# Transformer block with RWKV and gMLP mixing and a seven-product feed-forward

A Trainium2 kernel in Tile, and a series of changes to it. Each change is traced through the code, then its result is given.

The kernel normalizes the input and projects it. Generators that interleave RWKV, gMLP and modulation work then form the mixing output. Matrix operands are split into a high and a low float32r part, and TensorE adds three partial products in PSUM for each block. The feed-forward input is worked column by column from weight tiles in the five-slot pool `wp`, and `Put` stores blocks and block sums in `q_dram`. The output side runs `product` calls of `NH` = 11 trips, in which `bulk` issues weight and row loads and `pending` holds generators that finish rows step by step. Tile derives the ordering from the reads and writes of each tile, and `pin` and `keep_in_program_order` hold selected instructions to the written order.

## The inputs

The reference program's inputs, by name, type and shape:

~~~text
x: float32 [1, 1024, 1024]
c: float32 [1, 1024]
emb_ln_g: float32 [1024]
emb_ln_b: float32 [1024]
w_ada: float32 [1, 1024, 6144]
b_ada: float32 [1, 6144]
w_in: float32 [1, 1024, 2848]
mu_shift: float32 [1, 1824]
sg_ln_g: float32 [1, 512]
sg_ln_b: float32 [1, 512]
w_s: float32 [1, 4, 128, 128]
b_s: float32 [1, 4, 128]
w0: float32 [1, 512]
w_up: float32 [1, 64, 512]
a0: float32 [1, 512]
a_up: float32 [1, 64, 512]
g_up: float32 [1, 160, 512]
k_k: float32 [1, 512]
k_a: float32 [1, 512]
r_k: float32 [1, 8, 64]
lnx_g: float32 [1, 512]
lnx_b: float32 [1, 512]
w_out: float32 [1, 1024, 1024]
ln1_g: float32 [1, 1024]
ln1_b: float32 [1, 1024]
w_ffn_in: float32 [1, 1024, 5632]
w_ffn_out: float32 [1, 2816, 1024]
ln2_g: float32 [1, 1024]
ln2_b: float32 [1, 1024]
~~~

## The kernel

This version passes the check below. Parts that the changes do not touch are left out, as marked.

~~~python
import math
from contextlib import ExitStack
import concourse.bass as bass
import concourse.tile as tile
from concourse import mybir
from concourse.masks import make_identity
from concourse._compat import with_exitstack
F32 = mybir.dt.float32
F32R = mybir.dt.float32r
F16 = mybir.dt.float16
AF = mybir.ActivationFunctionType
ALU = mybir.AluOpType
PSUM = bass.MemoryType.PSUM
DRAM = bass.MemoryType.DRAM
P = 128
S = 1024
D = 1024
NK = D // P
MIX = 512
FFN = 2816
NF = FFN // P
NH = NF // 2
ALPHA = 2.0 ** 0.25
LN_EPS = 1e-5
GN_EPS = 64e-5
KAPPA = math.exp(-0.5)
C = 64
TS = 1024.0
LAG = 24
FILL = 1
FILL2 = 3.6
FILLP = 3.25
LAGL = 24
FILL3 = 3.6
PJ0 = 11
NZ = 7
MIXN = 3
FILLM = 6
WABUF = 4
XBUF = 14
NA = 1
NBB = 2
HRI = 1
WLV = (0,)
NM = 3
NSML = 3
HLG = 9
NCOL = 3
RLATE = 10
MODC = 0.5
GDEL = 7
# ... lines 52 to 55 left out
EB = 0
H2V = (0, 1, 2, 3, 7)
A1G = (0, 2)
OM = ()
OS = ()
OY = 4
OA = 2
KO = (0, 1, 2, 4, 5, 6, 3, 7)
MB = (3, 3, 3, 3)
MP = 8
SD0 = 8
W4, W5 = 7, 5
GELU_A = math.sqrt(2.0 / math.pi)
GELU_B = math.sqrt(0.044715)
@with_exitstack
def kernel_body(ctx, tc, inp, out, dbg=None):
    nc = tc.nc
    dbg = dbg or {}
    V, A, G, T = nc.vector, nc.scalar, nc.gpsimd, nc.tensor
    def dump(name, ap, fn=None):
        if name in dbg:
            d = dbg[name]
            nc.sync.dma_start(fn(d) if fn else d, ap)
    def f(ap):
        return ap.bitcast(F32)
    const = ctx.enter_context(tc.tile_pool(name="const", bufs=1))
    dram = ctx.enter_context(tc.tile_pool(name="dram", bufs=1, space=DRAM))
    wp = ctx.enter_context(tc.tile_pool(name="wp", bufs=5))
    psA = ctx.enter_context(tc.tile_pool(name="psA", bufs=3, space=PSUM))
    psR = ctx.enter_context(tc.tile_pool(name="psR", bufs=5, space=PSUM))
    def pmm(name):
        return psA.tile([P, 512], F32, tag="mm", name=name)
    def pst(name):
        return psR.tile([P, 512], F32, tag="rk", name=name)
    actx = ExitStack()
    ca = actx.enter_context(tc.tile_pool(name="ca", bufs=1))
    y_dram = dram.tile([D, S], F32, name="y_dram")
    x1_dram = dram.tile([S, D], F32, name="x1_dram")
    g_dram = dram.tile([MIX, S], F32, name="g_dram")
    v_dram = dram.tile([S, MIX], F32, name="v_dram")
    w_dram = dram.tile([P, 4, 2, P], F32, name="w_dram")
    gt_dram = dram.tile([16, P], F32, name="gt_dram")
    def cst(shape, name, pool=None, dt=F32):
        return (pool or const).tile(shape, dt, tag=name, name=name)
    ident = cst([P, P], "ident")
    make_identity(nc, ident)
    ones1 = cst([P, 1], "ones1")
    G.memset(ones1, 1.0)
# ... lines 104 to 107 left out
    with tc.using_default_side("right"):
        cst([P, 88], "gapr", ctx.enter_context(tc.tile_pool(name="gr", bufs=1)))
        hp = hctx.enter_context(tc.tile_pool(name="hp", bufs=1))
        agp = hctx.enter_context(tc.tile_pool(name="agp", bufs=1))
    hh = hp.tile([P, NK, S], F32R, tag="hh", name="hh")
    hl = hp.tile([P, NK, S], F32R, tag="hl", name="hl")
    ag, ab = (agp.tile([P, D], F32, tag=n, name=n) for n in ("ag", "ab"))
    ra = actx.enter_context(tc.tile_pool(name="ra", bufs=1))
# ... lines 116 to 119 left out
    lora = ra.tile([P, S], F32, tag="lora", name="lora")
    wup = ra.tile([P, MIX], F32, tag="wup", name="wup")
    rkv = actx.enter_context(tc.tile_pool(name="rkv", bufs=NZ))
    sctx = ExitStack()
    st = sctx.enter_context(tc.tile_pool(name="st", bufs=1))
    xs = []
    for t in range(8):
        x = st.tile([P, D], F32, tag="x", name=f"x{t}", bufs=XBUF)
        if t < 4:
            nc.sync.dma_start(x, inp["x"][0, t * P:(t + 1) * P, :])
        xs.append(x)
    stg = cst([P, P], "stg", st)
    V.memset(stg, 0.0)
    row = {}
    nrow = 0
    stg2 = cst([48, P], "stg2", st)
# ... lines 136 to 164 left out
    def cl(n, i=0, w=1):
        return cols[:, row[n] + i:row[n] + i + w]
# ... lines 167 to 172 left out
    def ln_stats(pool, src, n, eps, rstd, nmean, tag, pin=lambda i: i):
        st = pool.tile([P, n // 512, 6], F32, tag=tag + "st", name=tag + "st")
        for i in range(n // 512):
            pin(V.bn_stats(out=st[:, i, :], in_=src[:, i * 512:(i + 1) * 512]))
        mv = pool.tile([P, 2], F32, tag=tag + "mv", name=tag + "mv")
        pin(V.bn_aggr(out=mv, in_=st))
        ve = pool.tile([P, 1], F32, tag=tag + "ve", name=tag + "ve")
# ... lines 180 to 182 left out
    def wload(src, n):
        wr = wp.tile([P, NK, n], F32, tag="w", name="wr")
        nc.sync.dma_start(wr, src.rearrange("(k p) n -> p k n", p=P))
        return wr
    def wsplit(wr, eng=V, alloc=None):
        shape = [int(s) for s in wr.shape]
        alloc = alloc or (lambda name: wp.tile(shape, F32R, tag="w", name=name))
# ... lines 190 to 207 left out
    def drain(gen):
        while True:
            try:
                next(gen)
            except StopIteration as e:
                return e.value
    w_in = inp["w_in"][0]
    w_ada = inp["w_ada"][0]
    def ada(b, pool):
        acc = pool.tile([P, 1024], F32, tag="acc", name="acc", bufs=2)
        for k in range(NK):
            wa = pool.tile([P, 1024], F32, tag="wa", name="wa", bufs=WABUF)
# ... lines 220 to 239 left out
    with sctx:
        pc = pst("pc")
        T.transpose(pc[:, 0:8], stc, ident[0:8, 0:8])
        ct = st.tile([P, 8], F32, tag="ct", name="ct")
# ... lines 244 to 247 left out
        def hrs(hf):
# ... lines 249 to 251 left out
            hr[hf] = [st.tile([P, 2, 512], F32, tag="x", name=f"hr{hf}{k}", bufs=XBUF) for k in range(4)]
# ... lines 253 to 262 left out
        inx = lambda name: st.tile([P, NK, P], F32R, tag="x", name=name, bufs=XBUF)
# ... lines 264 to 282 left out
        wr = wp.tile([P, NK, 96], F32, tag="w", name="wr")
# ... lines 284 to 287 left out
        pfirst = [[None, None] for _ in range(3)]
        def some(i, hf, k0, k1):
            (wh, wl), m = wfirst[i]
            if k0 == 0:
                pfirst[i][hf] = (pst if i else pmm)("lo")
            cs, ps = slice(hf * 512, hf * 512 + 512), pfirst[i][hf][0:m, :]
            for k in range(k0, k1):
                T.matmul(ps, wh[:, k, 0:m], hh[:, k, cs], start=(k == 0), stop=False)
                T.matmul(ps, wh[:, k, 0:m], hl[:, k, cs], start=False, stop=False)
                T.matmul(ps, wl[:, k, 0:m], hh[:, k, cs], start=False, stop=(k == NK - 1))
        def makeh(b, hf, g=None, n0=0):
            for k in range(4 * b, 4 * b + 4):
                cs, hk = slice(hf * 512, hf * 512 + 512), hr[hf][k // 2][:, k % 2, :]
# ... lines 301 to 333 left out
        with masks:
# ... lines 335 to 347 left out
            LV = (1, 2, 4, 8, 16, 32)
# ... lines 349 to 386 left out
        def sx(shape, name, dt=F32):
            return st.tile(shape, dt, tag="x", name=name, bufs=XBUF)
# ... lines 389 to 394 left out
        def shift(pp, z0, z1, m, mi):
            mu, om = cl("mu", mi), omu[:, mi:mi + 1]
            bd = ra.tile([P, 1], F32, tag="bd", name="bd", bufs=2)
# ... lines 398 to 421 left out
        for q in range(4):
            for hf in range(2):
# ... lines 424 to 429 left out
                go = st.tile([P, 512], F32, tag="go", name="go", bufs=2)
                A.activation(go, pg, AF.Copy)
                nc.scalar.dma_start(g_dram[qs, ts], go)
        wsr = st.tile([P, 4, P], F32, tag="wsr", name="wsr")
# ... lines 434 to 436 left out
        wsT = st.tile([P, 4, P], F32, tag="wsT", name="wsT")
        cgd = st.tile([P, 4, P], F32, tag="cgd", name="cgd")
# ... lines 439 to 442 left out
        one2 = st.tile([P, P], F32, tag="one2", name="one2")
# ... lines 444 to 446 left out
        bsr = st.tile([P, 4, P], F32, tag="bsr", name="bsr")
# ... lines 448 to 456 left out
    rw = mctx.enter_context(tc.tile_pool(name="rw", bufs=1))
    T1, T2 = (rw.tile([P, 4, 2, P], F16, tag=n, name=n) for n in ("T1", "T2"))
    for tt in (T1, T2):
        G.memset(tt, 0.0)
    def rt(n, tag, name=None, shape=None, bufs=None, dt=F32):
        return rw.tile(shape or [P, n], dt, tag=tag, name=name or tag, bufs=bufs)
    def proj(q, res):
        for i, nm in enumerate("rkv"):
            c0 = 1024 + i * 512 + q * P
            pp = yield from mm_ws(wsplit(wload(w_in[:, c0:c0 + P], P)), hh, hl, P, pmm)
            z0 = rkv.tile([P, 512], F32, tag="z", name=f"{nm}{q}a")
            z1 = rkv.tile([P, 512], F32, tag="z", name=f"{nm}{q}b")
# ... lines 469 to 471 left out
    def bc(ap, n, w):
        return ap.unsqueeze(1).to_broadcast([P, n, w])
    def rwkv(q, hf, zr, zk, zv, carry):
        def rs(shape, tag, name=None, dt=F32, bufs=2):
            return rw.tile(shape, dt, tag=tag, name=name or tag, bufs=bufs)
# ... lines 477 to 526 left out
        AR = rs([P, 2, 8, C], "AR")
# ... lines 528 to 530 left out
        BK = rt(0, "BK", shape=[P, 4, 4, C])
# ... lines 532 to 539 left out
        def bonus():
            ps = pst("pb")
            T.matmul(ps, bo, rk, start=True, stop=True)
            V.tensor_tensor(out=bn, in0=ps, in1=v, op=ALU.mult)
# ... lines 544 to 547 left out
        AW = rt(0, "AW", shape=[P, 4, 2, P])
        SB = rs([P, 4, 2, 2, 3 * C], "SB")
        UV = rs([P, 4, 2, 2, C], "UV")
# ... lines 551 to 591 left out
        def each(fn):
            for t in range(4):
                for h in range(2):
                    for p in range(2):
                        fn(slice(p * 64, p * 64 + 64), t, h)
        def v8(ap):
            return ap.rearrange("p t h j -> p (t h) j")
        def ps4(ps):
            return ps.rearrange("p (t h j) -> p t h j", t=4, h=2)
        def v16(name):
            return rt(0, "zy", name, [P, 4, 2, C], 4, F16)
        def q16(name):
            return rt(0, "q16", name, [P, 4, 2, C], 2, F16)
        def mm8(ps, l, r, start=True, stop=True):
            o = ps4(ps)
            each(lambda pp, t, h: T.matmul(o[pp, t, h, :], l[pp, t, h, :], r[pp, t, h, :],
                                                     start=start, stop=stop))
            return ps.rearrange("p (x j) -> p x j", j=C)
        for e, (pp, _) in enumerate(half):
            A.activation(T1[pp, :, :, e * C:e * C + C], SB[pp, :, e, :, 0:C], AF.Copy)
        for e, (pp, _) in enumerate(half):
            V.tensor_tensor(out=T2[pp, :, :, e * C:e * C + C], in0=SB[pp, :, e, :, 0:C],
                            in1=T1[pp, :, :, e * C:e * C + C], op=ALU.subtract)
        def diag(fn):
            for t in range(4):
                for h in range(2):
                    fn(t, h)
        ps = pst("q1")
        o = ps4(ps)
        diag(lambda t, h: T.matmul(o[:, t, h, :], T1[:, t, h, :], i16, start=True, stop=True))
        yield
        Y = v16("Y")
        V.tensor_tensor(out=v8(Y), in0=ps.rearrange("p (x j) -> p x j", j=C), in1=bc(lm[1], 8, C), op=ALU.mult)
        G.tensor_tensor(out=v8(Y), in0=v8(Y), in1=bc(i16, 8, C), op=ALU.add)
        Z = v16("Z")
        for e, (pp, _) in enumerate(half):
            G.tensor_tensor(out=Z[pp], in0=T1[pp, :, :, e * C:e * C + C],
                            in1=lmT[pp].unsqueeze(1).unsqueeze(1).to_broadcast([C, 4, 2, C]), op=ALU.mult)
        G.tensor_tensor(out=v8(Z), in0=v8(Z), in1=bc(i16, 8, C), op=ALU.add)
        for m in LV[1:]:
            yield
            ps = pst("q")
            o = ps4(ps)
            diag(lambda t, h: T.matmul(o[:, t, h, :], T1[:, t, h, :], Y[:, t, h, :], start=True, stop=True))
            o = ps.rearrange("p (x j) -> p x j", j=C)
            Q = q16("Q")
# ... lines 638 to 641 left out
            V.tensor_tensor(out=v8(Yn), in0=o, in1=v8(Y), op=ALU.add)
            if m == LV[-1]:
                Ym = q16("Ym")
                V.tensor_tensor(out=v8(Ym), in0=v8(Yn), in1=bc(i16, 8, C), op=ALU.subtract)
            o = mm8(pst("z"), Q, Z)
            Zn = v16("Z")
            V.tensor_tensor(out=v8(Zn), in0=o, in1=v8(Z), op=ALU.add)
            Y, Z = Yn, Zn
# ... lines 650 to 652 left out
        def estep(t, h):
            T.matmul(o[:, t, h, :], T1[:, t, h, :], Y[:, t, h, :], start=True, stop=False)
            T.matmul(o[:, t, h, :], T2[:, t, h, :], Y[:, t, h, :], start=False, stop=True)
        diag(estep)
        E = q16("E")
# ... lines 658 to 662 left out
        W = q16("W")
# ... lines 664 to 667 left out
        def zstep(pp, t, h):
            T.matmul(o2[pp, t, h, :], E[pp, t, h, :], Z[pp, t, h, :], start=True, stop=False)
            T.matmul(o2[pp, t, h, :], E[pp, t, h, :], W[pp, t, h, :], start=False, stop=True)
        each(zstep)
        Z16 = Z
        Z = rt(0, "Zf", "Zf", [P, 4, 2, C])
# ... lines 674 to 684 left out
        AU = rt(0, "AU", shape=[P, 4, 2, C])
# ... lines 686 to 697 left out
        def c64(ps):
            return ps.rearrange("p (c j) -> p c j", j=C)
        G1 = rt(0, "G1", "G1", [P, 4, 2, C])
        RH = rt(0, "RH", "RH", [P, 4, 2, C])
# ... lines 702 to 712 left out
        def hstep(ps, lhs, rhs):
            o = c64(ps)
            for c in range(8):
                for h in range(2):
                    T.matmul(o[h * 64:h * 64 + 64, c, :], lhs(c // 2, c % 2, h), rhs(c // 2, c % 2, h), start=True, stop=True)
# ... lines 718 to 729 left out
        ST = rt(0, "ST", shape=[P, 9, C])
# ... lines 731 to 777 left out
    def gelu2(ps, dst):
        s = dst
        A.activation(s, ps, AF.Square, scale=GELU_B)
        V.scalar_tensor_tensor(out=s, in0=s, scalar=1.0, in1=ps, op0=ALU.add, op1=ALU.mult)
        A.activation(s, s, AF.Tanh, scale=GELU_A)
        V.scalar_tensor_tensor(out=dst, in0=s, scalar=1.0, in1=ps, op0=ALU.add, op1=ALU.mult)
    def projg(c0):
        res = []
        pp = yield from mm_ws(wsplit(wload(w_in[:, c0:c0 + P], P)), hh, hl, P, pmm)
        for ps in pp:
            z = gm.tile([P, 512], F32, tag="gz", name="gz", bufs=2)
# ... lines 789 to 791 left out
    def late(c0, tail, side=iter(())):
        run = None
        for g in range(4):
            gen, i, zz = projg(c0 + g * P), 0, None
            while True:
                try:
                    w = next(gen)
                except StopIteration as e:
                    zz = e.value
                    break
                yield w
                i += 1
                if g == 3 and i >= SD0 and i % 2 == 0:
                    w = next(side, None)
                    if w:
                        yield w
                if run and i >= GDEL and next(run, None) is not None:
                    yield 1
            if run:
                yield from run
            run = tail(g, zz)
        yield from run
    def gmlp_v():
        def tail(g, zz):
            for tp in range(2):
                ps = pst("vt")
                for t in range(4):
                    T.transpose(ps[:, t * P:(t + 1) * P], zz[tp][:, t * P:(t + 1) * P], ident)
                vs = gm.tile([P, 4, P], F32, tag="gs", name="vs", bufs=2)
                A.activation(vs, ps.rearrange("p (t d) -> p t d", t=4), AF.Copy)
                for t in range(4):
                    V.bn_stats(out=vst[:, 4 * tp + t, g, :], in_=vs[:, t, :])
                nc.sync.dma_start(v_dram[tp * 512:tp * 512 + 512, g * P:(g + 1) * P].rearrange("(t p) d -> p t d", p=P), vs)
                yield 1
        yield from late(512, tail)
        for t in range(8):
            V.bn_aggr(out=vmv[:, t, :], in_=vst[:, t, :, :])
# ... lines 829 to 831 left out
    def gmlp_u():
        def tail(g, zz):
            ws = gm.tile([P, 2, P], F32, tag="ws", name="ws")
            nc.sync.dma_start(ws, w_dram[:, g, :, :])
            for tp in range(2):
                vt = gm.tile([P, 4, P], F32, tag="gs", name="vt", bufs=2)
                nc.sync.dma_start(vt, v_dram[tp * 512:tp * 512 + 512, g * P:(g + 1) * P].rearrange("(t p) d -> p t d", p=P))
                for t in range(4):
                    i = 4 * tp + t
                    G.tensor_scalar(out=vt[:, t, :], in0=vt[:, t, :], scalar1=vrs[:, i:i + 1], scalar2=vnm[:, i:i + 1],
                                    op0=ALU.mult, op1=ALU.add)
# ... lines 843 to 848 left out
                so2 = so.rearrange("p t w -> p (t w)")
                G.tensor_tensor(out=so2, in0=so2, in1=zz[tp], op=ALU.mult)
                nc.sync.dma_start(y_dram[g * P:(g + 1) * P, tp * 512:tp * 512 + 512], so2)
                if g == 3 and tp:
                    skipfirst()
                yield 3
        yield from late(0, tail, out_a())
    def modrest():
        for j in range(16, 48, 4):
            acc = gm.tile([P, 512], F32, tag="acc", name="acc")
            for k in range(0, NK, 2):
                wa = wp.tile([P, 2, 512], F32, tag="w", name="wa2")
                nc.sync.dma_start(wa, w_ada[k * P:(k + 2) * P, j * P:(j + 4) * P].rearrange("(k p) n -> p k n", p=P))
                for i in range(2):
                    if k + i == 0:
                        V.tensor_scalar(out=acc, in0=wa[:, 0, :], scalar1=csl[:, 0:1], scalar2=None, op0=ALU.mult)
                    else:
                        V.scalar_tensor_tensor(out=acc, in0=wa[:, i, :], scalar=csl[:, k + i:k + i + 1], in1=acc,
                                               op0=ALU.mult, op1=ALU.add)
                yield MODC
            pm = pst("pm")
            for i in range(4):
                T.matmul(pm[:, i:i + 1], acc[:, i * P:(i + 1) * P], ones1, start=True, stop=True)
            V.tensor_tensor(out=modc[:, j:j + 4], in0=pm[:, 0:4], in1=bada[:, j:j + 4], op=ALU.add)
        V.scalar_tensor_tensor(out=s2c, in0=modc[:, 32:40], scalar=1.0, in1=cl("g1", 0, 8), op0=ALU.add, op1=ALU.mult)
        V.scalar_tensor_tensor(out=b2c, in0=modc[:, 32:40], scalar=1.0, in1=cl("b1", 0, 8), op0=ALU.add, op1=ALU.mult)
        V.tensor_tensor(out=b2c, in0=b2c, in1=modc[:, 24:32], op=ALU.add)
        for i, j in ((0, 16), (1, 40)):
            pg = pst("pg")
            T.transpose(pg[0:8, 0:P], modc[:, j:j + 8], ident)
            gr = wp.tile([8, P], F32, tag="w", name="gr")
            V.tensor_copy(gr, pg[0:8, 0:P])
            G.dma_start(gt_dram[i * 8:i * 8 + 8, :], gr)
    def outk(t, k):
        i = KO.index(k)
        o, c = i % 4 * 2, i // 4 * 512
        return t[:, o:o + 2, c:c + 512]
    def out_w(k):
        if not gt1:
            gt1.append(wp.tile([P, D], F32, tag="w", name="gt1"))
            nc.gpsimd.dma_start(gt1[0], gt_dram[0:8, :].rearrange("r w -> (r w)").unsqueeze(0).to_broadcast([P, D]))
        wr = wp.tile([P, D], F32, tag="w", name="wor")
        nc.sync.dma_start(wr, inp["w_out"][0, k * P:(k + 1) * P, :])
        V.tensor_tensor(out=wr, in0=wr, in1=gt1[0], op=ALU.mult)
        w2 = wr.rearrange("p (n w) -> p n w", n=2)
        A.activation(outk(hh, k), w2, AF.Copy)
        V.tensor_tensor(out=outk(hl, k), in0=w2, in1=f(outk(hh, k)), op=ALU.subtract)
    def out_a():
        for k in KO[0:4]:
            out_w(k)
            yield OA
        m0.append(mixout(0))
        next(m0[0])
    def out_b():
        for i, k in enumerate(KO[4:]):
            out_w(k)
            yield OY
            for _ in range(MB[i]):
                yield next(m0[0])
    def mixout(t, wide=None):
        tsl = slice(t * P, (t + 1) * P)
# ... lines 910 to 913 left out
        elif t > 3:
            yh, yl = (bl[0].tile([P, NK, P], F32R, tag=n, name=n) for n in ("yh", "yl"))
            ya, yr = (bl[0].tile([P, 4, P], F32, tag="yr", name="yr") for _ in range(2))
        else:
            ya, yr = (rkv.tile([P, 4, P], F32, tag="z", name="yr") for _ in range(2))
            yh, yl = ([rkv.tile([P, 4, P], F32R, tag="z", name=n) for _ in range(2)] for n in ("yh", "yl"))
        def rows(y, k0, k1):
            return y[:, k0:k1, :] if t > 3 else y[k0 // 4][:, k0 % 4:(k1 - 1) % 4 + 1, :]
        def part(k0, k1, yr):
            nc.sync.dma_start(yr, src[:, k0:k1, :])
            A.activation(rows(yh, k0, k1), yr, AF.Copy)
            V.tensor_tensor(out=rows(yl, k0, k1), in0=yr, in1=f(rows(yh, k0, k1)), op=ALU.subtract)
        if t:
            part(0, 4, ya)
# ... lines 928 to 933 left out
        for n, i in [(n, i) for kr in ((0, 4), (4, 6), (6, 7), (7, 8)) for n in range(2) for i in range(*kr)]:
            k = KO[i]
            if k == 3 and n == 0 and t == 0:
                part(3, 4, ya[:, 3:4, :])
            if k == NK - 1 and n == 0:
                part(NK - 1, NK, yr[:, 3:4, :])
                if t == 4:
                    yield 0
            ps = pss[n]
            T.matmul(ps, rows(yh, k, k + 1)[:, 0, :], outk(hh, k)[:, n, :], start=(i == 0), stop=False)
            T.matmul(ps, rows(yh, k, k + 1)[:, 0, :], outk(hl, k)[:, n, :], start=False, stop=False)
            T.matmul(ps, rows(yl, k, k + 1)[:, 0, :], outk(hh, k)[:, n, :], start=False, stop=(k == NK - 1))
            yield 3
        return pss
    bl, gt1, m0 = [], [], []
    early, x4 = [], []
    m4 = []
    rsa, nma = cst([P, 8], "rsa"), cst([P, 8], "nma")
    def rowload(dst, n):
        nc.sync.dma_start(dst, inp[n].unsqueeze(0).to_broadcast([P, D]))
    def skip(t, x, second):
        nc.sync.dma_start(x, inp["x"][0, t * P:(t + 1) * P, :])
        tc.keep_in_program_order(A.activation(x, x, AF.Identity, bias=nma[:, t:t + 1], scale=rsa[:, t:t + 1]))
        for n, e in ((0, G), (1, second)):
            ns = slice(n * 512, n * 512 + 512)
            tc.keep_in_program_order(e.tensor_tensor(out=x[:, ns], in0=x[:, ns], in1=ag[:, ns], op=ALU.mult))
            e.tensor_tensor(out=x[:, ns], in0=x[:, ns], in1=ab[:, ns], op=ALU.add)
    def norm1(pool, t, x, sk, mo, pin=lambda i: i, mid=()):
# ... lines 962 to 964 left out
        rr = pool.tile([P, 2], F32, tag="rr1", name="rr1")
        ln_stats(pool, x, D, LN_EPS, rr[:, 0:1], rr[:, 1:2], "b", pin)
        for fn in mid:
            fn()
        pin(A.activation(x, x, AF.Identity, bias=rr[:, 1:2], scale=rr[:, 0:1]))
        nc.sync.dma_start(x1_dram[t * P:(t + 1) * P, :], x)
    rowload(ag, "emb_ln_g")
    rowload(ab, "emb_ln_b")
# ... lines 973 to 975 left out
    def skipfirst():
        sb = rw.tile([P, 3, D], F32, tag="SB", name="rows", bufs=2)
        sk.extend([sb[:, 0, :], sb[:, 1, :], sb[:, 2, :]])
        skip(0, sk[0], G)
    def mixfirst():
        sk.append(rw.tile([P, D], F32, tag="AR", name="xAR", bufs=2))
        nxt = m0[0]
        for t in range(4):
            r = wp.tile([P, D], F32, tag="w", name="mr")
            if t == 3:
                x4.append(wp.tile([P, D], F32, tag="w", name="x4"))
# ... lines 987 to 1000 left out
        with tc.using_default_side("right"):
            bl.append(wctx.enter_context(tc.tile_pool(name="bl", bufs=1)))
# ... lines 1003 to 1015 left out
    def chain(*g):
        for x in g:
            yield from x
# ... lines 1019 to 1022 left out
        def __init__(self, *gens):
            self.gens = list(gens)
            self.got = 0
# ... lines 1026 to 1032 left out
        def rest(self):
            while self.gens:
                drain(self.gens.pop(0))
            self.got = 0
    def step(g):
        try:
            next(g)
            return True
        except StopIteration:
            return False
    drain(proj(0, z[0]))
    gmx = ExitStack()
    gm = gmx.enter_context(tc.tile_pool(name="gm", bufs=1))
    vst = gm.tile([P, 8, 4, 6], F32, tag="vst", name="vst")
    vmv = gm.tile([P, 8, 2], F32, tag="vmv", name="vmv")
    vrs, vnm = (gm.tile([P, 8], F32, tag=n, name=n) for n in ("vrs", "vnm"))
# ... lines 1049 to 1086 left out
    early_fo = fctx.enter_context(tc.tile_pool(name="pre", bufs=1)).tile([P, 2, 512], F32, tag="fo", name="fo")
    ap = fi.enter_context(tc.tile_pool(name="ap", bufs=1))
    w4 = fi.enter_context(tc.tile_pool(name="w4", bufs=W4))
    w5 = fi.enter_context(tc.tile_pool(name="w5", bufs=W5))
    sp = fi.enter_context(tc.tile_pool(name="sp", bufs=4))
    a1h, a1l = (ap.tile([P, NK, 512], F32R, tag=n, name=n) for n in ("a1h", "a1l"))
    q_dram = [[dram.tile([min(2, NH - k), P, 1024], F32, name=f"q{j}_{k}")
               for k in range(0, NH, 2)] for j in range(7)]
    pinned = []
    def pin(ins):
        return tc.keep_in_program_order(ins) if pinned else ins
    def pair4(name):
        return w4.tile([P, 2, 512], F32R, tag="w4", name=name)
    keep = tc.keep_in_program_order
    def w5t(name):
        return w5.tile([P, 2, 512], F32R, tag="w5", name=name)
# ... lines 1103 to 1108 left out
    def tmp(name):
        return ft.tile([P, 512], F32, tag="tmp", name=name, bufs=8)
    def tsub(o, a, b):
        return pin(V.tensor_tensor(out=o, in0=a, in1=b, op=ALU.subtract))
    def tsum(a, b, e):
        t = sp.tile([P, 4, P], F32, tag="ts", name="ts")
        pin(e.tensor_tensor(out=t, in0=a, in1=b, op=ALU.subtract))
        return t
    def part(j, o, src):
        sl = slice(j * P, (j + 1) * P)
        pin(A.activation(a2h[:, o:o + 4, sl], src, AF.Copy))
        yield
        pin(V.tensor_tensor(out=a2l[:, o:o + 4, sl], in0=src, in1=f(a2h)[:, o:o + 4, sl], op=ALU.subtract))
    def parts(o, src):
        for j in range(4):
            drain(part(j, o, src(j)))
# ... lines 1125 to 1129 left out
    class Col:
# ... lines 1131 to 1139 left out
        def load(self, o):
            return wload(w_fi[:, o + self.m * P:o + (self.m + 1) * P], P)
        def comb(self, src):
            return comb(src, "wc", self.pool.tile([P, 2, 512], F32R, tag="w5", name="wc") if self.pool else None)
# ... lines 1144 to 1150 left out
        def first(self, alloc=pmm, w=None):
            self.p1 = self.prod(alloc("p1"), w or comb(self.g0, "wc"), a1h, a1l, O1)
        def copy(self):
            pin(A.activation(self.b, self.p1, AF.Copy))
        def second(self, w=None):
            self.prod(self.p1, w or comb(self.g1, "wc"), a1h, a1l, O2, True)
        def silu(self):
            self.sg = tmp("sg")
            pin(A.activation(self.sg, self.p1, AF.Silu))
        def sums(self, e=None):
            wu = self.wu or self.load(FFN)
            self.u0, self.u1 = wu[:, 0:4, :], wu[:, 4:8, :]
            self.t1 = tsum(self.u0, self.g0, e)
            self.t2 = tsum(self.u1, self.t1, e)
        def sums2(self, e=None):
            self.t3 = tsum(self.u1, self.u0, e)
            self.t4 = tsum(self.g1, self.t2, e)
# ... lines 1168 to 1238 left out
        def value(self):
            self.f1 = tmp("u4")
            pin(A.activation(self.f1, self.b, AF.Copy))
            pin(V.tensor_tensor(out=self.f1, in0=self.e, in1=self.f1, op=ALU.add))
        def gate(self):
            pin(V.tensor_tensor(out=self.sg, in0=self.b, in1=self.sg, op=ALU.mult))
            self.f0 = self.sg
        def finish(self):
            u2 = self.u2
            pin(V.tensor_tensor(out=u2, in0=self.e, in1=u2, op=ALU.add))
            pin(A.activation(u2, u2, AF.Silu))
            pin(V.tensor_tensor(out=self.f1, in0=self.f1, in1=u2, op=ALU.mult))
    banks = []
    with ExitStack() as bctx:
        bp = bctx.enter_context(tc.tile_pool(name="bp", bufs=2))
        xs = x4 + [bp.tile([P, D], F32, tag="x", name="xb", bufs=3) for t in range(3)]
        ys = [[p.tile([P, NK, P], dt, tag=n, name="yw") for dt in (F32R, F32R, F32)]
# ... lines 1256 to 1260 left out
        s2 = [sp.tile([P, 4, P], F32, tag="s2", name="s2") for j in range(4)]
        def sums_a(j):
            r, r0 = raw[j + 4], raw[j]
            tsub(r0[:, 0:4, :], r0[:, 0:4, :], r[:, 0:4, :])
            tsub(s2[j], r[:, 4:8, :], r0[:, 0:4, :])
        def sums_b(j):
            r, r0 = raw[j + 4], raw[j]
            pin(V.tensor_tensor(out=r[:, 0:4, :], in0=r[:, 0:4, :], in1=r[:, 4:8, :], op=ALU.add))
            tsub(r0[:, 4:8, :], r0[:, 4:8, :], s2[j])
        def feat(t, x):
            p, n = (w4, "w4") if t < 5 else (w5, "w5")
            r = p.tile([P, NK, P], F32, tag=n, name="h2r")
# ... lines 1273 to 1288 left out
                def low():
                    tc.keep_in_program_order((G if t in A1G else V).tensor_tensor(
                        out=a1l[:, :, tsl], in0=r, in1=f(a1h)[:, :, tsl], op=ALU.subtract))
# ... lines 1292 to 1296 left out
        def steps(g, n):
            for _ in range(n):
                next(g)
# ... lines 1300 to 1329 left out
        with tc.using_default_side("right"):
            aq = fi.enter_context(tc.tile_pool(name="aq", bufs=1))
        a2h, a2l = (aq.tile([P, 20, 512], F32R, tag=n, name=n) for n in ("a2h", "a2l"))
# ... lines 1333 to 1335 left out
        def begin(c, w):
            c.first(w=w)
            T.matmul(c.b, a1h[:, 0, 0:P], a1h[:, 0, :], start=True, stop=True)
# ... lines 1339 to 1361 left out
    ft = fi.enter_context(tc.tile_pool(name="ft", bufs=1))
# ... lines 1363 to 1365 left out
    def split2(pool, tag, src, name, t=None):
        if t is None:
            t = pool.tile([P, 2, 512], F32R, tag=tag, name=name)
        pin(A.activation(t[:, 0, :], src, AF.Copy))
        pin(V.tensor_tensor(out=t[:, 1, :], in0=src, in1=f(t[:, 0, :]), op=ALU.subtract))
        return t
# ... lines 1372 to 1374 left out
    def hook():
        if tails and next(tails[0], True):
            tails.pop(0)
    class Put:
        def __init__(self, j, kk, t):
            self.j, self.kk, self.t = j, kk, t
            self.q = w5.tile([P, 2, 512], F32R, tag="w5", name="qp")
            pin(A.activation(self.q[:, 0, :], t, AF.Copy))
        def end(self):
            q = self.q
            pin(V.tensor_tensor(out=q[:, 1, :], in0=self.t, in1=f(q[:, 0, :]), op=ALU.subtract))
            nc.sync.dma_start(q_dram[self.j][self.kk // 2][self.kk % 2], f(q).rearrange("p i n -> p (i n)"))
    def lower(kk, lo):
        p = Put(QA11, kk, lo.f0)
        p.end()
        sub(lo.f0, lo.f0, lo.f1)
        p = Put(QS3, kk, lo.f0)
        yield
        p.end()
    def upper(kk, lo, c):
        a, b = Put(QA12, kk, c.f0), Put(QA22, kk, c.f1)
        a.end()
        b.end()
        pin(V.tensor_tensor(out=lo.f1, in0=lo.f1, in1=c.f1, op=ALU.add))
        sub(c.f1, c.f1, lo.f0)
        a, b = Put(QS1, kk, lo.f1), Put(QS2, kk, c.f1)
        yield
        a.end()
        b.end()
        sub(c.f0, c.f0, c.f1)
        a = Put(QS4, kk, c.f0)
        yield
        a.end()
    for i, m in enumerate(order):
        c = cs[i]
        def make(i=i):
            if 4 <= i + 2 < len(order):
                cs[i + 2] = Col(order[i + 2], True)
        if i:
            c.rest(cs[i - 1], cs[i + 1] if i + 1 < len(order) else None, make)
            while tails:
                hook()
        else:
            c.rest0(*cs[1:4])
        if i == len(order) - 4:
            nc.sync.dma_start(early_fo, w_fo[0:2 * P, 0:512].rearrange("(k p) n -> p k n", p=P))
        if i % 2 == 0:
            lo = c
            tails.append(lower(m % NH, lo))
        else:
            tails.append(upper(m % NH, lo, c))
    c.finish()
    while tails:
        hook()
    pinned.clear()
    def qload(t, j, kk, q):
        q.dma_start(f(t).rearrange("p i n -> p (i n)"), q_dram[j][kk // 2][kk % 2])
        return t
    def wtile(name, dt=F32R):
        return wp.tile([P, 2, 512], dt, tag="w", name=name)
    fps = [qload(wtile("fp"), QA11, i, nc.scalar) for i in range(5)]
    fi.close()
    with ExitStack() as octx:
        ob = octx.enter_context(tc.tile_pool(name="ob", bufs=1))
        B11 = ob.tile([P, NH, 512], F32, tag="b11", name="b11")
        ahead = [(fps[i], split2(ob, "s", early_fo[:, i, :], "ws", ob.tile([P, 2, 512], F32R, tag="s", name="ws", bufs=2)))
                 for i in range(2)]
        ring = octx.enter_context(tc.tile_pool(name="ring", bufs=4))
        nring = [0]
        def rtile(name):
            nring[0] += 1
            return (ring if nring[0] % 3 else ob).tile([P, 2, 512], F32R, tag="s", name=name, bufs=4 if nring[0] % 3 else 2)
        op = octx.enter_context(tc.tile_pool(name="op", bufs=1))
        R = [op.tile([P, D], F32, tag=f"r{t}", name=f"r{t}") for t in range(8)]
        gt2, lg, lb = (op.tile([P, D], F32, tag=n, name=n) for n in ("gt2", "lg", "lb"))
        s1, s5 = (op.tile([P, 4, 512], F32, tag=n, name=n) for n in ("s1", "s5"))
        cst([P, 752], "gapo", op)
        bw = octx.enter_context(tc.tile_pool(name="bw", bufs=1))
        B12, B21, B22 = (bw.tile([P, NH, 512], F32, tag=n, name=n) for n in ("b12", "b21", "b22"))
        half = lambda n: slice(n * 512, n * 512 + 512)
        def wfo(t, i, j, k0, k1, q=nc.scalar):
            q.dma_start(t[:, k0:k1, :], w_fo[(i * NH + k0) * P:(i * NH + k1) * P, half(j)]
                              .rearrange("(k p) n -> p k n", p=P))
        def stile(name):
            return bw.tile([P, 4, 512], F32, tag="s", name=name)
        st2 = op.tile([P, 8, 2, 6], F32, tag="st2", name="st2")
        pending = []
        bulk = []
        def b11(k):
            return early_fo[:, k, :] if k < 2 else B11[:, k, :]
        def product(q, w, pss, more=False, pre=None, tail=0, done=None, every=2, ahead=(), dq=nc.sync, now=False):
            last = []
            def mm(t, kk, fs, ws):
                ts = slice(t * P, (t + 1) * P)
                T.matmul(pss[t], fs[:, 0, ts], ws[:, 0, :], start=kk == 0 and not more, stop=False,
                         skip_group_check=more)
                T.matmul(pss[t], fs[:, 0, ts], ws[:, 1, :], start=False, stop=False, skip_group_check=more)
                T.matmul(pss[t], fs[:, 1, ts], ws[:, 0, :], start=False, stop=kk == NH - 1, skip_group_check=more)
            for kk in range(NH):
                if bulk:
                    for fn in bulk.pop(0):
                        fn()
                if pre:
                    pre(kk)
                for at, g in pending:
                    if kk >= at:
                        next(g, None)
                if kk < len(ahead):
                    fs, ws = ahead[kk]
                else:
                    fs = fps.pop(0) if fps else qload(wtile("fp") if kk < NH - tail + 5 else rtile("fp"), q, kk, dq)
                    if kk == NH - tail:
                        wt = [p.tile([P, 5, 2, 512], F32R, tag=n, name="wt") for p, n in ((ob, "b11"), (bw, "b12"))]
                    j = kk - NH + tail
                    ws = split2(ring, "s", w[:, kk, :], "ws", wt[j // 5][:, j % 5] if j >= 0 and tail else rtile("ws"))
                if kk >= NH - tail:
                    last.append((kk, fs, ws))
                    continue
                for t in range(4):
                    mm(t, kk, fs, ws)
            for at, g in pending:
                if at == 0 or tail:
                    drain(g)
            pending[:] = [(0, g) for at, g in pending if at and not tail]
            for t in range(4):
                for x in last:
                    mm(t, *x)
                g = done(t, pss[t])
                if tail:
                    drain(g)
                    continue
                if now:
                    next(g)
                pending.append((1 + every * t, g))
        psa = [pmm("fo") if t < 3 else pst("fo") for t in range(4)]
        psb = [pst("fo") for t in range(4)]
        def add(e, o, a, b, op=ALU.add):
            tc.keep_in_program_order(e.tensor_tensor(out=o, in0=a, in1=b, op=op))
        def norm2(t):
            r2 = R[t]
            mv = op.tile([P, 2], F32, tag="omv", name="omv", bufs=2)
            V.bn_aggr(out=mv, in_=st2[:, t, :, :])
            ve = op.tile([P, 1], F32, tag="ove", name="ove", bufs=2)
            V.tensor_scalar(out=ve, in0=mv[:, 1:2], scalar1=LN_EPS, scalar2=None, op0=ALU.add)
            rr = op.tile([P, 1], F32, tag="orr", name="orr", bufs=2)
            G.tensor_tensor(out=rr, in0=ve, in1=nhalf[:, 0:1], op=ALU.pow)
            for n in range(2):
                V.scalar_tensor_tensor(out=r2[:, half(n)], in0=r2[:, half(n)], scalar=mv[:, 0:1], in1=lg[:, half(n)],
                                       op0=ALU.subtract, op1=ALU.mult)
                yield
            for n in range(2):
                V.scalar_tensor_tensor(out=r2[:, half(n)], in0=r2[:, half(n)], scalar=rr, in1=lb[:, half(n)],
                                       op0=ALU.mult, op1=ALU.add)
                (G if t < 4 else nc.sync).dma_start(out[0, t * P:(t + 1) * P, half(n)], r2[:, half(n)])
                yield
        def stats(t, n):
            V.bn_stats(out=st2[:, t, n, :], in_=R[t][:, half(n)])
        def rows(*l):
            for dst, src in l:
                nc.scalar.dma_start(dst, src.unsqueeze(0).to_broadcast([P, D]))
        for k in range(2, NH, 2):
            wfo(B11, 0, 0, k, min(k + 2, NH), G)
        diff = lambda o, a, b, k: add(V, o[:, k, :], a[:, k, :], b[:, k, :], ALU.subtract)
        gab = stile("gab").rearrange("p (i a) n -> p i (a n)", i=2)
        u4 = stile("u4")
        def temp():
            return op.tile([P, 512], F32, tag="v", name="v", bufs=2)
        def gated(t, n, src, out=None):
            out = temp() if out is None else out
            add(V, out, src, gt2[:, half(n)], ALU.mult)
            yield
            add(V, R[t][:, half(n)], R[t][:, half(n)], out)
        def copied(dst):
            def done(t, ps):
                A.activation(dst[:, t, :], ps, AF.Copy)
                yield
            return done
        def row(t, i, j, k0, k1):
            return lambda: wfo(t, i, j, k0, min(k1, NH))
        def xrow(t):
            return lambda: nc.scalar.dma_start(R[t], x1_dram[t * P:(t + 1) * P, :])
        gain = lambda: rows((gab[:, 0, :], inp["ln1_g"][0]))
        bias = lambda: rows((gab[:, 1, :], inp["ln1_b"][0]))
        gate2 = lambda: rows((gt2, gt_dram[8:16, :].rearrange("r w -> (r w)")))
        b12, b21, b22 = ([row(t, i, j, k, k + 2) for k in range(0, NH, 2)] for t, i, j in ((B12, 0, 1), (B21, 1, 0), (B22, 1, 1)))
        at = {8: [b12[0]], 10: [b12[1]], 11: [xrow(0), gain], 12: [b12[2]], 13: [xrow(1), bias], 14: [b12[3]], 16: [b12[4]], 17: [b21[0]], 18: [b12[5], xrow(2)], 19: [b21[1]], 20: [b21[2], xrow(3)], 21: [b21[3]], 22: [b22[0]], 23: [b21[4]], 24: [b22[1]], 25: [b21[5], xrow(4)], 26: [b22[2]], 27: [b22[3]], 28: [b22[4], xrow(5)], 29: [b22[5]], 30: [gate2], 31: [xrow(6)], 33: [xrow(7)]}
        bulk += [at.get(k, []) for k in range(34)]
        def skip2(t):
            for i, op in ((0, ALU.mult), (1, ALU.add)):
                add(V, R[t], R[t], gab[:, i, :], op)
                yield
                yield
        def two(k, k0, o, a, b):
            for x in range(2 * (k - k0), min(2 * (k - k0) + 2, NH)):
                if x >= 0:
                    diff(o, a, b, x)
        del fps[0:2]
        product(QA11, B11, psa, ahead=ahead, dq=nc.scalar, done=copied(s1))
        def pre5(k):
            add(V, B11[:, k, :], B12[:, k, :], b11(k), ALU.subtract)
            if k == 4:
                A.activation(gab, gab, AF.Copy, scale=ALPHA)
            if k in (7, 9):
                pending.append((0, skip2(k // 2 - 3)))
        product(QS1, B11, psb, pre=pre5, done=copied(s5))
        def pre2(k):
            if k in (0, 2, 5, 9):
                pending.append((0, skip2(2 + (0, 2, 5, 9).index(k))))
            two(k, 5, B11, B22, B11)
        def done2(t, ps):
            yield from gated(t, 0, ps)
            yield
            stats(t, 0)
            yield
        product(QA12, B21, psa, True, pre=pre2, done=done2)
        def done6(t, ps):
# ... lines 1591 to 1593 left out
            x = s5[:, t, :]
            add(V, x, u, x, ALU.subtract)
            yield
            yield
            yield from gated(t + 4, 0, x, x)
            yield
        def pre6(k):
            diff(B12, B22, B12, k)
            if k in (3, 5):
                pending.append((0, skip2(6 + (k == 5))))
            if k == 6:
                rows((lg, inp["ln2_g"][0]), (lb, inp["ln2_b"][0]))
        product(QS2, B11, psb, True, pre=pre6, done=done6, now=True)
        def done3(t, ps):
            u = s1[:, t, :]
            add(V, u, ps, u)
            yield
            yield from gated(t, 1, u, u)
            yield
            stats(t, 1)
            yield
            yield from norm2(t)
            yield
        product(QS4, B22, psb, True, pre=lambda k: diff(B21, B21, B11, k), done=done3)
# ... lines 1618 to 1626 left out
        def done4(t, ps):
            drain(gated(t + 4, 0, ps))
            stats(t + 4, 0)
            yield from norm2(t + 4)
            yield
        product(QA22, B21, psa, True, tail=9, done=done4)
    fctx.close()
_INS = ['x', 'c', 'emb_ln_g', 'emb_ln_b', 'w_ada', 'b_ada', 'w_in', 'mu_shift', 'sg_ln_g', 'sg_ln_b', 'w_s', 'b_s',
        'w0', 'w_up', 'a0', 'a_up', 'g_up', 'k_k', 'k_a', 'r_k', 'lnx_g', 'lnx_b', 'w_out', 'ln1_g', 'ln1_b',
        'w_ffn_in', 'w_ffn_out', 'ln2_g', 'ln2_b']
_OUTS = [((1, 1024, 1024), 'float32')]
def kernel(**inputs):
# ... lines 1639 to 1645 left out
    for name in _INS:
        a = _np.ascontiguousarray(inputs[name])
        arrays[f"in_{name}_dram"] = a
        args[name] = nc.dram_tensor(f"in_{name}_dram", a.shape, _mybir.dt.from_np(a.dtype), kind="ExternalInput").ap()
    outs = []
    for i, (shape, dtype) in enumerate(_OUTS):
        dt = _mybir.dt.from_np(_np.dtype(dtype))
        outs.append(nc.dram_tensor(f"out_{i}_dram", shape, dt, kind="ExternalOutput").ap())
# ... lines 1654 to 1658 left out
~~~

## The check

Each version is built for the chip and then run in the instruction-level simulator with its race detector on. The run must end, and the outputs must be finite and agree with the reference within bounds. A version can fail by a data race (a PSUM bank conflict among them), a semaphore race, a deadlock, NaN or inf, wrong values, a read of memory that it has not written, or a refusal by the build. The simulator fills memory that was never written with NaN and refuses most reads of bytes that still belong to an earlier tile. Tile gives a tile its slot at its first write; tiles of one tag take their slots in the order in which the code first writes them, while other ready work may be reordered; a deadlock over slots is found when the kernel is built.

## Change 1, to the kernel above

This one passes the check and is taken as given; a later change starts from it.

~~~diff
--- before.py
+++ after.py
@@ -630,6 +630,8 @@
         G.tensor_tensor(out=v8(Z), in0=v8(Z), in1=bc(i16, 8, C), op=ALU.add)
         for m in LV[1:]:
             yield
+            if q == 3 and hf and m == LV[3]:
+                skipfirst()
             ps = pst("q")
             o = ps4(ps)
             diag(lambda t, h: T.matmul(o[:, t, h, :], T1[:, t, h, :], Y[:, t, h, :], start=True, stop=True))
@@ -849,8 +851,6 @@
                 so2 = so.rearrange("p t w -> p (t w)")
                 G.tensor_tensor(out=so2, in0=so2, in1=zz[tp], op=ALU.mult)
                 nc.sync.dma_start(y_dram[g * P:(g + 1) * P, tp * 512:tp * 512 + 512], so2)
-                if g == 3 and tp:
-                    skipfirst()
                 yield 3
         yield from late(0, tail, out_a())
     def modrest():
~~~

## Change 2, to the kernel above

~~~diff
--- before.py
+++ after.py
@@ -1405,6 +1405,12 @@
         a = Put(QS4, kk, c.f0)
         yield
         a.end()
+    def qload(t, j, kk, q):
+        q.dma_start(f(t).rearrange("p i n -> p (i n)"), q_dram[j][kk // 2][kk % 2])
+        return t
+    def wtile(name, dt=F32R):
+        return wp.tile([P, 2, 512], dt, tag="w", name=name)
+    fps = []
     for i, m in enumerate(order):
         c = cs[i]
         def make(i=i):
@@ -1423,16 +1429,12 @@
             tails.append(lower(m % NH, lo))
         else:
             tails.append(upper(m % NH, lo, c))
+        if i >= len(order) - 5:
+            fps.append(qload(wtile("fp"), QA11, len(fps), nc.scalar))
     c.finish()
     while tails:
         hook()
     pinned.clear()
-    def qload(t, j, kk, q):
-        q.dma_start(f(t).rearrange("p i n -> p (i n)"), q_dram[j][kk // 2][kk % 2])
-        return t
-    def wtile(name, dt=F32R):
-        return wp.tile([P, 2, 512], dt, tag="w", name=name)
-    fps = [qload(wtile("fp"), QA11, i, nc.scalar) for i in range(5)]
     fi.close()
     with ExitStack() as octx:
         ob = octx.enter_context(tc.tile_pool(name="ob", bufs=1))
@@ -1557,8 +1559,14 @@
         bias = lambda: rows((gab[:, 1, :], inp["ln1_b"][0]))
         gate2 = lambda: rows((gt2, gt_dram[8:16, :].rearrange("r w -> (r w)")))
         b12, b21, b22 = ([row(t, i, j, k, k + 2) for k in range(0, NH, 2)] for t, i, j in ((B12, 0, 1), (B21, 1, 0), (B22, 1, 1)))
-        at = {8: [b12[0]], 10: [b12[1]], 11: [xrow(0), gain], 12: [b12[2]], 13: [xrow(1), bias], 14: [b12[3]], 16: [b12[4]], 17: [b21[0]], 18: [b12[5], xrow(2)], 19: [b21[1]], 20: [b21[2], xrow(3)], 21: [b21[3]], 22: [b22[0]], 23: [b21[4]], 24: [b22[1]], 25: [b21[5], xrow(4)], 26: [b22[2]], 27: [b22[3]], 28: [b22[4], xrow(5)], 29: [b22[5]], 30: [gate2], 31: [xrow(6)], 33: [xrow(7)]}
-        bulk += [at.get(k, []) for k in range(34)]
+        at = {}
+        for k, fns in ((8, b12[0:1]), (10, b12[1:2]), (12, b12[2:3]), (13, [gain]), (14, b12[3:4]), (15, [bias]), (16, b12[4:5]),
+                       (17, b12[5:6]), (18, [xrow(0)]), (19, b21[0:1]), (20, [xrow(1)] + b21[1:2]), (21, b21[2:3]), (22, [xrow(2)]),
+                       (23, b21[3:4]), (24, [xrow(3)] + b22[0:1]), (25, b21[4:5]), (26, b22[1:2]), (27, [xrow(4)] + b21[5:6]),
+                       (28, b22[2:3]), (29, b22[3:4]), (30, [xrow(5)] + b22[4:5]), (31, b22[5:6]),
+                       (32, [gate2]), (33, [xrow(6)]), (35, [xrow(7)])):
+            at[k] = fns
+        bulk += [at.get(k, []) for k in range(36)]
         def skip2(t):
             for i, op in ((0, ALU.mult), (1, ALU.add)):
                 add(V, R[t], R[t], gab[:, i, :], op)
@@ -1572,14 +1580,14 @@
         product(QA11, B11, psa, ahead=ahead, dq=nc.scalar, done=copied(s1))
         def pre5(k):
             add(V, B11[:, k, :], B12[:, k, :], b11(k), ALU.subtract)
-            if k == 4:
+            if k == 7:
                 A.activation(gab, gab, AF.Copy, scale=ALPHA)
-            if k in (7, 9):
-                pending.append((0, skip2(k // 2 - 3)))
+            if k in (9, 10):
+                pending.append((0, skip2(k - 9)))
         product(QS1, B11, psb, pre=pre5, done=copied(s5))
         def pre2(k):
-            if k in (0, 2, 5, 9):
-                pending.append((0, skip2(2 + (0, 2, 5, 9).index(k))))
+            if k in (2, 4, 7, 10):
+                pending.append((0, skip2(2 + (2, 4, 7, 10).index(k))))
             two(k, 5, B11, B22, B11)
         def done2(t, ps):
             yield from gated(t, 0, ps)
~~~

The change issues the five `fps` loads inside the last five column iterations, and moves most `bulk` loads, the `gab` scaling and the `skip2` starts for rows 0 to 5 to other steps. Two things are to be checked: whether each `gab`, `R`, `B12`, `B21` and `B22` load is issued before its first reader, and whether `wp` has slots for every column load while `fps` tiles are held.

Number the `kk` trips of successive products from 0, 11 to a product; `bulk.pop(0)` runs first in a trip, then `pre(kk)`. `b12` loads at 8, 10, 12, 14, 16, 17 lead the `pre5` reads at 11, 13, 15, 17, 19, 21. `b21` at 19 to 27 leads `split2` at 22 to 32, and `b22` at 24 to 31 leads `two` at 27 to 32. `gain` and `bias` at 13 and 15 lead the scaling at 18. `xrow(0)` to `xrow(7)` at 18, 20, 22, 24, 27, 30, 33, 35 lead `skip2` at 20, 21, 24, 26, 29, 32, 36, 38. The loads hold.

`wp` has five slots. A column uses two weight tiles, and `make` builds column i + 2 in iteration i. Let n be the first of the last five iterations. It loads column n + 2, then `fps[0]`, which stays live for `ahead`. Iteration n + 1 loads column n + 3, then asks for `fps[1]`: 2 + 1 + 2 slots are taken.

The columns' remaining `A.activation` steps, such as those in `comb`, are pinned, in program order behind that `nc.scalar` load. The load waits for a slot, the slot for those steps, the steps for the load.

Verdict: it deadlocks.

Result: the version deadlocked.

~~~text
DeadlockException: Deadlock detected!
Tile fp_11536 (needed by I-11537, InstDMACopy from kernel.py::1409) is waiting for a slot of tag 'w' of pool 'wp' (bufs=5); all of that tag's slots are held by fp_11379, wr_11320, wr_11322, wr_11474, wr_11476.
If the tiles on a line above must be live at the same time, raise bufs= for their tag or give some of them another tag.
  line 1662, in kernel: with _tile.TileContext(nc) as tc:
~~~

## Change 3, to the kernel above

This one passes the check and is taken as given; a later change starts from it.

~~~diff
--- before.py
+++ after.py
@@ -1405,6 +1405,12 @@
         a = Put(QS4, kk, c.f0)
         yield
         a.end()
+    def qload(t, j, kk, q):
+        q.dma_start(f(t).rearrange("p i n -> p (i n)"), q_dram[j][kk // 2][kk % 2])
+        return t
+    def wtile(name, dt=F32R):
+        return wp.tile([P, 2, 512], dt, tag="w", name=name)
+    fps = []
     for i, m in enumerate(order):
         c = cs[i]
         def make(i=i):
@@ -1423,6 +1429,8 @@
             tails.append(lower(m % NH, lo))
         else:
             tails.append(upper(m % NH, lo, c))
+        if i >= len(order) - 5:
+            fps.append(qload(wtile("fp"), QA11, len(fps), nc.scalar))
     c.finish()
     while tails:
         hook()
@@ -1557,7 +1565,7 @@
         bias = lambda: rows((gab[:, 1, :], inp["ln1_b"][0]))
         gate2 = lambda: rows((gt2, gt_dram[8:16, :].rearrange("r w -> (r w)")))
         b12, b21, b22 = ([row(t, i, j, k, k + 2) for k in range(0, NH, 2)] for t, i, j in ((B12, 0, 1), (B21, 1, 0), (B22, 1, 1)))
-        at = {8: [b12[0]], 10: [b12[1]], 11: [xrow(0), gain], 12: [b12[2]], 13: [xrow(1), bias], 14: [b12[3]], 16: [b12[4]], 17: [b21[0]], 18: [b12[5], xrow(2)], 19: [b21[1]], 20: [b21[2], xrow(3)], 21: [b21[3]], 22: [b22[0]], 23: [b21[4]], 24: [b22[1]], 25: [b21[5], xrow(4)], 26: [b22[2]], 27: [b22[3]], 28: [b22[4], xrow(5)], 29: [b22[5]], 30: [gate2], 31: [xrow(6)], 33: [xrow(7)]}
+        at = {8: [b12[0]], 10: [b12[1]], 11: [gain], 12: [b12[2]], 13: [bias], 14: [b12[3]], 15: [xrow(0)], 16: [b12[4]], 17: [b21[0]], 18: [b12[5], xrow(1)], 19: [b21[1]], 20: [b21[2], xrow(2)], 21: [b21[3]], 22: [b22[0], xrow(3)], 23: [b21[4]], 24: [b22[1]], 25: [b21[5], xrow(4)], 26: [b22[2]], 27: [b22[3]], 28: [b22[4], xrow(5)], 29: [b22[5]], 30: [gate2], 31: [xrow(6)], 33: [xrow(7)]}
         bulk += [at.get(k, []) for k in range(34)]
         def skip2(t):
             for i, op in ((0, ALU.mult), (1, ALU.add)):
~~~

## Change 4, to the kernel above

~~~diff
--- before.py
+++ after.py
@@ -1432,7 +1432,7 @@
         return t
     def wtile(name, dt=F32R):
         return wp.tile([P, 2, 512], dt, tag="w", name=name)
-    fps = [qload(wtile("fp"), QA11, i, nc.scalar) for i in range(5)]
+    fps = [qload(wtile("fp"), QA11, i, nc.scalar) for i in range(3)]
     fi.close()
     with ExitStack() as octx:
         ob = octx.enter_context(tc.tile_pool(name="ob", bufs=1))
@@ -1557,8 +1557,11 @@
         bias = lambda: rows((gab[:, 1, :], inp["ln1_b"][0]))
         gate2 = lambda: rows((gt2, gt_dram[8:16, :].rearrange("r w -> (r w)")))
         b12, b21, b22 = ([row(t, i, j, k, k + 2) for k in range(0, NH, 2)] for t, i, j in ((B12, 0, 1), (B21, 1, 0), (B22, 1, 1)))
-        at = {8: [b12[0]], 10: [b12[1]], 11: [xrow(0), gain], 12: [b12[2]], 13: [xrow(1), bias], 14: [b12[3]], 16: [b12[4]], 17: [b21[0]], 18: [b12[5], xrow(2)], 19: [b21[1]], 20: [b21[2], xrow(3)], 21: [b21[3]], 22: [b22[0]], 23: [b21[4]], 24: [b22[1]], 25: [b21[5], xrow(4)], 26: [b22[2]], 27: [b22[3]], 28: [b22[4], xrow(5)], 29: [b22[5]], 30: [gate2], 31: [xrow(6)], 33: [xrow(7)]}
-        bulk += [at.get(k, []) for k in range(34)]
+        bulk += [[], [], [], [], b12[0:1],
+                 b12[1:2], b12[2:3], b12[3:4], b12[4:5], b12[5:6], [gain],
+                 [bias], b21[0:1], [], [xrow(0)], b21[1:2], [xrow(1)], b21[2:3], [xrow(2)], b21[3:4], [xrow(3)], b21[4:5],
+                 b21[5:6], [xrow(4)], b22[0:1], b22[1:2], [xrow(5)], b22[2:3], b22[3:4], b22[4:5], b22[5:6], [gate2], [xrow(6)],
+                 [], [xrow(7)]]
         def skip2(t):
             for i, op in ((0, ALU.mult), (1, ALU.add)):
                 add(V, R[t], R[t], gab[:, i, :], op)
@@ -1569,6 +1572,7 @@
                 if x >= 0:
                     diff(o, a, b, x)
         del fps[0:2]
+        fps += [qload(wtile("fp"), QA11, i, nc.scalar) for i in range(3, 5)]
         product(QA11, B11, psa, ahead=ahead, dq=nc.scalar, done=copied(s1))
         def pre5(k):
             add(V, B11[:, k, :], B12[:, k, :], b11(k), ALU.subtract)
~~~

The change loads three `fps` tiles before `fi.close()` and two after `del fps[0:2]`, and replaces the `at` table with a `bulk` list on other steps. Two things are to be checked: whether `fps.pop(0)` yields the `QA11` block matching each `kk`, and whether every `bulk` load is issued before the step that reads `gab`, `R`, `B12`, `B21` or `B22`.

The first list holds `QA11` blocks 0, 1, 2, and `ahead` takes `fps[0]` and `fps[1]`. `del fps[0:2]` leaves block 2, and the added line appends blocks 3 and 4. In `product`, `kk` 0 and 1 use `ahead`; `fps.pop(0)` then yields 2, 3, 4 at `kk` 2, 3, 4, and from 5 on `qload` receives `kk` itself. Three plus two tiles fill the five `wp` slots exactly. Block and `kk` agree.

Each `bulk` entry serves one trip, popped before `pre(kk)`, with 11 trips to a product. `b12` stands at 4 to 9, before the reads at 11 to 21. `gain` and `bias` at 10 and 11 precede the scaling at 15. `b21` at 12, 15, 17, 19, 21, 22 meets first reads at 22, 24, 26, 28, 30, 32. `b22` at 24, 25, 27, 28, 29, 30 meets `two` at 27 to 32. `xrow(0)` to `xrow(7)` at 14, 16, 18, 20, 23, 26, 32, 34 precede `skip2` at 18, 20, 22, 24, 27, 31, 36, 38. `gate2` at 31 precedes `done2`, the first to read `gt2`. Every load is written before its reader.

Verdict: it passes the check.

Result: the version passed the check.

## Change 5, on top of change 3

~~~diff
--- before.py
+++ after.py
@@ -1565,8 +1565,14 @@
         bias = lambda: rows((gab[:, 1, :], inp["ln1_b"][0]))
         gate2 = lambda: rows((gt2, gt_dram[8:16, :].rearrange("r w -> (r w)")))
         b12, b21, b22 = ([row(t, i, j, k, k + 2) for k in range(0, NH, 2)] for t, i, j in ((B12, 0, 1), (B21, 1, 0), (B22, 1, 1)))
-        at = {8: [b12[0]], 10: [b12[1]], 11: [gain], 12: [b12[2]], 13: [bias], 14: [b12[3]], 15: [xrow(0)], 16: [b12[4]], 17: [b21[0]], 18: [b12[5], xrow(1)], 19: [b21[1]], 20: [b21[2], xrow(2)], 21: [b21[3]], 22: [b22[0], xrow(3)], 23: [b21[4]], 24: [b22[1]], 25: [b21[5], xrow(4)], 26: [b22[2]], 27: [b22[3]], 28: [b22[4], xrow(5)], 29: [b22[5]], 30: [gate2], 31: [xrow(6)], 33: [xrow(7)]}
-        bulk += [at.get(k, []) for k in range(34)]
+        at = {}
+        for k, fns in ((8, b12[0:1]), (10, b12[1:2]), (12, b12[2:3]), (13, [gain]), (14, b12[3:4]), (15, [bias]), (16, b12[4:5]),
+                       (17, b12[5:6]), (18, [xrow(0)]), (19, b21[0:1]), (20, [xrow(1)] + b21[1:2]), (21, b21[2:3]), (22, [xrow(2)]),
+                       (23, b21[3:4]), (24, [xrow(3)] + b22[0:1]), (25, b21[4:5]), (26, b22[1:2]), (27, [xrow(4)] + b21[5:6]),
+                       (28, b22[2:3]), (29, b22[3:4]), (30, [xrow(5)] + b22[4:5]), (31, b22[5:6]),
+                       (32, [gate2]), (33, [xrow(6)]), (35, [xrow(7)])):
+            at[k] = fns
+        bulk += [at.get(k, []) for k in range(36)]
         def skip2(t):
             for i, op in ((0, ALU.mult), (1, ALU.add)):
                 add(V, R[t], R[t], gab[:, i, :], op)
@@ -1580,14 +1586,14 @@
         product(QA11, B11, psa, ahead=ahead, dq=nc.scalar, done=copied(s1))
         def pre5(k):
             add(V, B11[:, k, :], B12[:, k, :], b11(k), ALU.subtract)
-            if k == 4:
+            if k == 7:
                 A.activation(gab, gab, AF.Copy, scale=ALPHA)
-            if k in (7, 9):
-                pending.append((0, skip2(k // 2 - 3)))
+            if k in (9, 10):
+                pending.append((0, skip2(k - 9)))
         product(QS1, B11, psb, pre=pre5, done=copied(s5))
         def pre2(k):
-            if k in (0, 2, 5, 9):
-                pending.append((0, skip2(2 + (0, 2, 5, 9).index(k))))
+            if k in (2, 4, 7, 10):
+                pending.append((0, skip2(2 + (2, 4, 7, 10).index(k))))
             two(k, 5, B11, B22, B11)
         def done2(t, ps):
             yield from gated(t, 0, ps)
~~~

The change rebuilds the `at` table over 36 steps and starts the `gab` scaling and the `skip2` generators for rows 0 to 5 at later steps. Two things are to be checked: whether every `B12`, `B21` and `B22` row is loaded before `diff` or `split2` reads it, and whether each `skip2(t)` follows its `R[t]` load and `gab` scaling and precedes `gated` on that row.

Trips are numbered from 0 over products of 11, and a trip pops `bulk` before it calls `pre(kk)`. The six `b12` loads run at 8, 10, 12, 14, 16, 17; `pre5` needs their first rows at 11, 13, 15, 17, 19, 21. The `b21` loads run at 19, 20, 21, 23, 25, 27; `split2` needs them at 22, 24, 26, 28, 30, 32. The `b22` loads run at 24, 26, 28, 29, 30, 31; `two` reads them through `diff` at 27, 28, 29, 30, 31, 32. Each pair is in order.

`gain` at 13 and `bias` at 15 precede the scaling at 18. `xrow(0)` to `xrow(7)` run at 18, 20, 22, 24, 27, 30, 33, 35, and `skip2` starts at 20, 21, 24, 26, 29, 32, 36, 38, after both.

Entries with `at == 0` are drained when a product's trips end, before its `done` calls. Rows 0 to 5 are thus complete by the end of trip 32, ahead of `done2`, and rows 6 and 7 by the end of `QS2`, ahead of `done6`. `gate2` at 32 fills `gt2` before the first `gated` runs, and `gated` always finds finished rows.

Verdict: it passes the check.

Result: the version passed the check.

## Change 6, on top of change 1

~~~diff
--- before.py
+++ after.py
@@ -1532,8 +1532,8 @@
         def rows(*l):
             for dst, src in l:
                 nc.scalar.dma_start(dst, src.unsqueeze(0).to_broadcast([P, D]))
-        for k in range(2, NH, 2):
-            wfo(B11, 0, 0, k, min(k + 2, NH), G)
+        wfo(B11, 0, 0, 2, 4)
+        wfo(B11, 0, 0, 4, 6)
         diff = lambda o, a, b, k: add(V, o[:, k, :], a[:, k, :], b[:, k, :], ALU.subtract)
         gab = stile("gab").rearrange("p (i a) n -> p i (a n)", i=2)
         u4 = stile("u4")
@@ -1557,8 +1557,11 @@
         bias = lambda: rows((gab[:, 1, :], inp["ln1_b"][0]))
         gate2 = lambda: rows((gt2, gt_dram[8:16, :].rearrange("r w -> (r w)")))
         b12, b21, b22 = ([row(t, i, j, k, k + 2) for k in range(0, NH, 2)] for t, i, j in ((B12, 0, 1), (B21, 1, 0), (B22, 1, 1)))
-        at = {8: [b12[0]], 10: [b12[1]], 11: [xrow(0), gain], 12: [b12[2]], 13: [xrow(1), bias], 14: [b12[3]], 16: [b12[4]], 17: [b21[0]], 18: [b12[5], xrow(2)], 19: [b21[1]], 20: [b21[2], xrow(3)], 21: [b21[3]], 22: [b22[0]], 23: [b21[4]], 24: [b22[1]], 25: [b21[5], xrow(4)], 26: [b22[2]], 27: [b22[3]], 28: [b22[4], xrow(5)], 29: [b22[5]], 30: [gate2], 31: [xrow(6)], 33: [xrow(7)]}
-        bulk += [at.get(k, []) for k in range(34)]
+        bulk += [[row(B11, 0, 0, 6, 8)], [row(B11, 0, 0, 8, 10)], [row(B11, 0, 0, 10, 11)], [], b12[0:1],
+                 b12[1:2], b12[2:3], b12[3:4], b12[4:5], b12[5:6], [gain],
+                 [bias], b21[0:1], [], [xrow(0)], b21[1:2], [xrow(1)], b21[2:3], [xrow(2)], b21[3:4], [xrow(3)], b21[4:5],
+                 b21[5:6], [xrow(4)], b22[0:1], b22[1:2], [xrow(5)], b22[2:3], b22[3:4], b22[4:5], b22[5:6], [gate2], [xrow(6)],
+                 [], [xrow(7)]]
         def skip2(t):
             for i, op in ((0, ALU.mult), (1, ALU.add)):
                 add(V, R[t], R[t], gab[:, i, :], op)
@@ -1568,7 +1571,6 @@
             for x in range(2 * (k - k0), min(2 * (k - k0) + 2, NH)):
                 if x >= 0:
                     diff(o, a, b, x)
-        del fps[0:2]
         product(QA11, B11, psa, ahead=ahead, dq=nc.scalar, done=copied(s1))
         def pre5(k):
             add(V, B11[:, k, :], B12[:, k, :], b11(k), ALU.subtract)
~~~

The change moves `B11` loads to the scalar queue, partly into `bulk`, reschedules the other `bulk` loads, and removes `del fps[0:2]` before the first `product`. Two things are to be checked: whether each `B11` row is loaded before `split2` reads it, and whether each tile from `fps.pop(0)` holds the `QA11` block of the `kk` it is multiplied at.

Rows 2 to 5 of `B11` are loaded by the two `wfo` calls ahead of the first `product`; rows 0 and 1 come from `early_fo`. The first three `bulk` entries load rows 6 and 7, 8 and 9, and 10, at trips 0, 1 and 2. `bulk.pop(0)` runs at the top of a trip, and `split2` reads row `kk` at trip `kk`, so every row is written before its read and Tile orders the two. This place holds.

`fps` holds `QA11` blocks 0 to 4. `ahead` takes `fps[0]` and `fps[1]` by index, which leaves them in the list. With `del fps[0:2]` gone, the first `fps.pop(0)`, at `kk` 2, yields block 0. Trips 3, 4, 5, 6 get blocks 1, 2, 3, 4, two behind their weights; only from 7 on does `qload` receive the right `kk`.

Five of the eleven terms thus pair block `kk` - 2 with weight row `kk`. Nothing blocks or races, but the wrong sum goes through `copied(s1)` into `done3`, and `QA12` accumulates onto the same `psa`. The outputs are wrong numbers.

Verdict: it gives wrong values.

Result: the version gave wrong values.

~~~text
output 0 (1, 1024, 1024): relative error 8.399e-02 (under 2e-2 is asked for); farthest at (0, 962, 643): 0.17702952027320862 for -0.7283585667610168
~~~
